# A change to a kernel

A Trainium2 kernel in Tile for eight cores. Each change is traced through the code before it is run; then its result is given, and at the end why.

## The reference

~~~python
import jax, jax.numpy as jnp
from jax import lax
import numpy as np
D_MODEL = 1024
BATCH = 1
SEQ = 512
DEPTH = 1
CHUNK = 64
EPS = 1e-6
D_MIX = D_MODEL
ATT_HEADS = 8
ATT_KV_HEADS = 2
ATT_HEAD_DIM = 64
ATT_REP = ATT_HEADS // ATT_KV_HEADS
WINDOW = 128
WIN_CHUNKS = WINDOW // CHUNK
ATT_WIDTH = ATT_HEADS * ATT_HEAD_DIM
KV_WIDTH = ATT_KV_HEADS * ATT_HEAD_DIM
SGU_WIDTH = D_MIX - ATT_WIDTH
SGU_GROUPS = 4
SGU_GROUP_DIM = SGU_WIDTH // SGU_GROUPS
SGU_LEN = 128
IN_WIDTH = ATT_WIDTH + 2 * KV_WIDTH + 2 * SGU_WIDTH
PEER_HEADS = 8
N_KEYS = 128
N_EXPERTS = N_KEYS * N_KEYS
PEER_TOPK = 16
D_KEY = 256
D_HALF = D_KEY // 2
PEER_TOKEN_BLOCK = 128
kernel_name = "hybrid_swa_sink_gmlp_peer_block"
def _rms_norm(x, g):
    x32 = x.astype(jnp.float32)
    y = x32 * lax.rsqrt(jnp.mean(x32 * x32, axis=-1, keepdims=True) + EPS)
    return y.astype(x.dtype) * g
def _layer_norm(x, g):
    x32 = x.astype(jnp.float32)
    mu = jnp.mean(x32, axis=-1, keepdims=True)
    var = jnp.mean(jnp.square(x32 - mu), axis=-1, keepdims=True)
    return ((x32 - mu) * lax.rsqrt(var + EPS)).astype(x.dtype) * g
def _modulate(h, shift, scale):
    return h * (1 + scale[:, None, :]) + shift[:, None, :]
def _window_sink_attention(q, k, v, sinks):
    B, S = q.shape[:2]
    nc = S // CHUNK
    pad = WIN_CHUNKS - 1
    qc = q.reshape(B, nc, CHUNK, ATT_KV_HEADS, ATT_REP, ATT_HEAD_DIM)
    def band(t):
        t = t.reshape(B, nc, CHUNK, ATT_KV_HEADS, ATT_HEAD_DIM)
        t = jnp.pad(t, ((0, 0), (pad, 0), (0, 0), (0, 0), (0, 0)))
        return jnp.concatenate([t[:, i:i + nc] for i in range(WIN_CHUNKS)], axis=2)
    kb, vb = band(k), band(v)
    scores = jnp.einsum('bnqgrd,bnkgd->bngrqk', qc, kb).astype(jnp.float32) * (ATT_HEAD_DIM ** -0.5)
    key_chunk = jnp.arange(nc)[:, None] - pad + jnp.arange(WIN_CHUNKS * CHUNK)[None, :] // CHUNK
    valid = (key_chunk >= 0)[None, :, None, None, None, :]
    scores = jnp.where(valid, scores, jnp.finfo(jnp.float32).min)
    sink = jnp.broadcast_to(sinks.astype(jnp.float32).reshape(1, 1, ATT_KV_HEADS, ATT_REP, 1, 1),
                            scores.shape[:-1] + (1,))
    probs = jax.nn.softmax(jnp.concatenate([scores, sink], axis=-1), axis=-1)[..., :-1]
    out = jnp.einsum('bngrqk,bnkgd->bnqgrd', probs.astype(v.dtype), vb)
    return out.reshape(B, S, ATT_WIDTH)
def _spatial_gating(u, v, w_s, b_s, g_norm):
    B, S = u.shape[:2]
    nb = S // SGU_LEN
    vn = _layer_norm(v, g_norm).reshape(B, nb, SGU_LEN, SGU_GROUPS, SGU_GROUP_DIM)
    pos_chunk = jnp.arange(SGU_LEN) // CHUNK
    mask = pos_chunk[None, :] <= pos_chunk[:, None]
    w = jnp.where(mask[None], w_s, 0)
    mixed = jnp.einsum('gij,bnjgc->bnigc', w, vn) + b_s.T[None, None, :, :, None]
    return u * mixed.reshape(B, S, SGU_WIDTH)
def _peer(h, w_query, sub_keys, expert_down, expert_up):
    B, S, D = h.shape
    T = B * S
    xt = h.reshape(T, D)
    q = (xt @ w_query).reshape(T, PEER_HEADS, 2, D_HALF)
    s = jnp.einsum('thpd,hpnd->thpn', q, sub_keys).astype(jnp.float32)
    top_s, top_i = lax.top_k(s, PEER_TOPK)
    cand = (top_s[:, :, 0, :, None] + top_s[:, :, 1, None, :]).reshape(T, PEER_HEADS, PEER_TOPK * PEER_TOPK)
    best_s, best_c = lax.top_k(cand, PEER_TOPK)
    i1 = jnp.take_along_axis(top_i[:, :, 0], best_c // PEER_TOPK, axis=-1)
    i2 = jnp.take_along_axis(top_i[:, :, 1], best_c % PEER_TOPK, axis=-1)
    ids = (i1 * N_KEYS + i2).reshape(T, PEER_HEADS * PEER_TOPK)
    gates = jax.nn.softmax(best_s, axis=-1).reshape(T, PEER_HEADS * PEER_TOPK).astype(h.dtype)
    nb = T // PEER_TOKEN_BLOCK
    def block(args):
        xb, idb, gb = args
        a = jnp.einsum('tkd,td->tk', expert_down[idb], xb)
        act = jax.nn.gelu(a.astype(jnp.float32), approximate=False).astype(xb.dtype) * gb
        return jnp.einsum('tk,tkd->td', act, expert_up[idb])
    y = lax.map(block, (xt.reshape(nb, PEER_TOKEN_BLOCK, D),
                        ids.reshape(nb, PEER_TOKEN_BLOCK, -1),
                        gates.reshape(nb, PEER_TOKEN_BLOCK, -1)))
    return y.reshape(B, S, D)
def setup_float32(seed: int = 0) -> dict:
    key = jax.random.key(0)
    ks = jax.random.split(key, 20)
    D = D_MODEL
    nrm = lambda k, shape, s: jax.random.normal(k, shape, jnp.float32) * s
    gain = lambda k: 1.0 + nrm(k, (DEPTH, D), 0.05)
    return {
        "x": nrm(ks[0], (BATCH, SEQ, D), 1.0),
        "c": nrm(ks[1], (BATCH, D), 1.0),
        "w_ada": nrm(ks[2], (DEPTH, D, 6 * D), 0.5 * D ** -0.5),
        "b_ada": nrm(ks[3], (DEPTH, 6 * D), 0.01),
        "g_pre_mix": gain(ks[4]),
        "g_post_mix": gain(ks[5]),
        "g_pre_ffn": gain(ks[6]),
        "g_post_ffn": gain(ks[7]),
        "w_in": nrm(ks[8], (DEPTH, D, IN_WIDTH), D ** -0.5),
        "attn_sinks": nrm(ks[9], (DEPTH, ATT_HEADS), 1.0),
        "sgu_norm": 1.0 + nrm(ks[10], (DEPTH, SGU_WIDTH), 0.05),
        "sgu_w": nrm(ks[11], (DEPTH, SGU_GROUPS, SGU_LEN, SGU_LEN), SGU_LEN ** -0.5),
        "sgu_b": 1.0 + nrm(ks[12], (DEPTH, SGU_GROUPS, SGU_LEN), 0.1),
        "w_out": nrm(ks[13], (DEPTH, D_MIX, D), D_MIX ** -0.5),
        "peer_query": nrm(ks[14], (DEPTH, D, PEER_HEADS * D_KEY), D ** -0.5),
        "peer_keys": nrm(ks[15], (DEPTH, PEER_HEADS, 2, N_KEYS, D_HALF), D_HALF ** -0.5),
        "peer_down": nrm(ks[16], (DEPTH, N_EXPERTS, D), D ** -0.5),
        "peer_up": nrm(ks[17], (DEPTH, N_EXPERTS, D), D ** -0.5),
    }
def reference_float32(x, c, w_ada, b_ada, g_pre_mix, g_post_mix, g_pre_ffn, g_post_ffn, w_in, attn_sinks,
              sgu_norm, sgu_w, sgu_b, w_out, peer_query, peer_keys, peer_down, peer_up):
    c_act = jax.nn.silu(c)
    o1 = ATT_WIDTH
    o2 = o1 + KV_WIDTH
    o3 = o2 + KV_WIDTH
    o4 = o3 + SGU_WIDTH
    for l in range(DEPTH):
        mod = c_act @ w_ada[l] + b_ada[l]
        sh1, sc1, gt1, sh2, sc2, gt2 = jnp.split(mod, 6, axis=-1)
        h = _modulate(_rms_norm(x, g_pre_mix[l]), sh1, sc1)
        z = h @ w_in[l]
        q, k, v, su, sv = jnp.split(z, [o1, o2, o3, o4], axis=-1)
        a_out = _window_sink_attention(q, k, v, attn_sinks[l])
        b_out = _spatial_gating(jax.nn.gelu(su, approximate=False), jax.nn.gelu(sv, approximate=False),
                                sgu_w[l], sgu_b[l], sgu_norm[l])
        mix = jnp.concatenate([a_out, b_out], axis=-1) @ w_out[l]
        x = x + gt1[:, None, :] * _rms_norm(mix, g_post_mix[l])
        h = _modulate(_rms_norm(x, g_pre_ffn[l]), sh2, sc2)
        y = _peer(h, peer_query[l], peer_keys[l], peer_down[l], peer_up[l])
        x = x + gt2[:, None, :] * _rms_norm(y, g_post_ffn[l])
    return x
_drawn_inputs = setup_float32
def setup_float32(seed=0):
    import zlib
    import numpy as np
    out = dict(_drawn_inputs(seed))
    spreads = {}
    factors = {'g_post_ffn': 4.136, 'attn_sinks': 4.288}
    for name, (base, spread) in spreads.items():
        noise = np.random.default_rng([zlib.crc32(name.encode()), seed]).standard_normal(out[name].shape)
        drawn = base * np.exp(spread * noise) if base else spread * noise
        out[name] = __import__('jax').numpy.asarray(drawn.astype(out[name].dtype))
    for name, factor in factors.items():
        out[name] = (out[name] * factor).astype(out[name].dtype)
    return out
def setup_inputs():
    return {k: jnp.asarray(v).astype(jnp.bfloat16) for k, v in setup_float32(0).items()}
def reference(**inputs):
    out = reference_float32(**{k: v.astype(jnp.float32) for k, v in inputs.items()})
    return jax.tree.map(lambda v: v.astype(jnp.bfloat16), out)
~~~

## The kernel

This version passes the check below. Parts that the changes do not touch are left out, as marked.

~~~python
import numpy as np
import ml_dtypes
from contextlib import ExitStack
import concourse.bass as bass
import concourse.tile as tile
from concourse import mybir
F32 = mybir.dt.float32
BF = mybir.dt.bfloat16
F16 = mybir.dt.float16
I32 = mybir.dt.int32
ACT = mybir.ActivationFunctionType
ALU = mybir.AluOpType
AX = mybir.AxisListType
ET = mybir.EngineType
CORES = ("core_a", "core_b", "hbm")
GROUPS = [list(range(8))]
EPS = 1e-6
MAGIC = 8388608.0
NLE = "natural_log_exp_and_others"
def input_shard_spec():
    return {
        "sgu_w": (None, None, "hbm", None),
        "sgu_b": (None, None, "hbm"),
        "peer_query": (None, None, CORES),
        "peer_keys": (None, CORES, None, None, None),
        "peer_down": (None, CORES, None),
        "peer_up": (None, CORES, None),
    }
def kernel(tc, ins, outs):
    nc = tc.nc
    out = outs[0]
    flags_np = np.zeros((8, 128, 4), np.float32)
    for r in range(8):
        flags_np[r, :, 0] = r % 2
        flags_np[r, :, 1] = -1e30 if r == 0 else 0.0
    flags_d = nc.inline_tensor(flags_np, name="flags_c")
    p_, c_, q_ = np.ogrid[:128, :4, :64]
    sel_d = nc.inline_tensor((q_ == p_ % 16 * 4 + c_).astype(ml_dtypes.bfloat16).reshape(128, 256), name="sel_c")
    blk_np = np.zeros((128, 192), np.float32)
    blk_np[:, 0:128] = np.arange(128)[:, None] // 8 == np.arange(128)[None] // 8
    blk_np[0:64, 128:192] = np.arange(64)[:, None] // 4 == np.arange(64)[None] // 4
    blk_d = nc.inline_tensor(blk_np, name="blk_c")
    sy, sc, gp, ve, te = nc.sync, nc.scalar, nc.gpsimd, nc.vector, nc.tensor
    pid = gp.partition_id()
    spid = sy.partition_id()
    with ExitStack() as stack:
        cst = stack.enter_context(tc.tile_pool(name="cst", bufs=1))
        psum = stack.enter_context(tc.tile_pool(name="psum", bufs=8, space=bass.MemoryType.PSUM))
        stack.enter_context(tc.manual_schedule(engines={ET.PE, ET.DVE, ET.Activation, ET.Pool, ET.SP}))
        def ps(name, dt=F32):
            return psum.tile([128, 512 if dt == F32 else 1024], dt, tag="ps", name=name)
        def T(pool, name, shape, dt, **kw):
            return pool.tile(shape, dt, name=name, **kw)
        downT = T(cst, "downT", [128, 8, 2048], BF)
        wq = T(cst, "wq", [128, 8, 256], BF)
        keysT = T(cst, "keysT", [128, 2, 128], BF)
        hall = [T(cst, f"hall{hf}", [128, 8, 4, 64], BF) for hf in range(2)]
        lall = T(cst, "lall", [128, 8, 8, 64], BF)
        ident = T(cst, "ident", [128, 128], F32)
        identb = T(cst, "identb", [128, 128], BF)
# ... lines 61 to 66 left out
        onesb = T(cst, "onesb", [128, 128], BF)
        epsT = T(cst, "epsT", [128, 1], F32)
        flags = T(cst, "flags", [128, 4], F32)
        modall = T(cst, "modall", [128, 48], F32)
        modc = T(cst, "modc", [128, 48], F32)
        pc = T(cst, "pc", [128, 84], F32)
        scr = T(cst, "scr", [1, 8], F32)
        scrb = T(cst, "scrb", [1, 8], BF)
        gg2 = T(cst, "gg2", [128, 8], F32)
        x1T = T(cst, "x1T", [128, 8, 64], F32)
        h2h = [T(cst, f"h2h{hf}", [128, 4, 64], BF) for hf in range(2)]
        h2l = T(cst, "h2l", [128, 8, 64], BF)
        x1f = T(cst, "x1f", [128, 3, 128], F32)
        ggf = T(cst, "ggf", [128, 128], F32)
        ggl = T(cst, "ggl", [64, 256], F32)
        fs = ExitStack()
        fr = fs.enter_context(tc.tile_pool(name="front", bufs=1))
# ... lines 84 to 86 left out
        ADA = ((0, 3), (24, 2), (40, 1))
# ... lines 88 to 93 left out
        modl = [T(cst if e == 2 else fr, f"modl{e}", [128, n], F32) for e, (_, n) in enumerate(ADA)]
# ... lines 95 to 97 left out
        wo = ins["w_out"][0]
        def load_ada(e):
            c0, n = ADA[e]
            for k0 in (0, 4):
                sy.dma_start(out=w_ada[e][:, k0:k0 + 4, :],
                             in_=wa[:, k0:k0 + 4, bass.ds(spid * (n * 128) + c0 * 128, n * 128)])
        def load_wi(w, k0, k1, c0, c1):
            sy.dma_start(out=w[:, k0:k1, :], in_=wi[:, k0:k1, c0:c1])
        load_wi(wi_sv, 0, 4, 1280, 1792)
        wsn = T(fr, "wsn", [64, 4, 128], BF)
        wsl = T(fr, "wsl", [64, 4, 64], BF)
        sgw = ins["sgu_w"][0].rearrange("g i j -> i g j")
        sy.dma_start(out=wsn[:, :, 64:128], in_=sgw[:, :, bass.ds((spid % 2) * 64, 64)])
        load_ada(0)
        load_wi(wi_sv, 4, 8, 1280, 1792)
        sy.dma_start(out=flags[:], in_=flags_d[bass.ds(spid, 1), :, :].rearrange("o p f -> (o p) f"))
        for i, nm in enumerate(("g_pre_mix", "g_post_mix", "g_pre_ffn", "g_post_ffn")):
            sy.dma_start(out=prow[i * 8:i * 8 + 8, :], in_=col(ins[nm][0]))
        load_wi(wi_qkv, 0, 2, 0, 768)
        dns = []
        def load_down(n):
            for _ in range(n):
                e = len(dns)
                if e >= 8:
                    return
                dn = T(cst, f"dn{e}", [128, 2, 1024], BF, tag="dn", bufs=5)
                sy.dma_start(out=dn[:], in_=ins["peer_down"][0, e * 256:e * 256 + 256, :].rearrange(
                    "(a p) d -> p a d", p=128))
                dns.append(dn)
        sc.dma_start(out=crow[:], in_=col(ins["c"][0]))
        sc.dma_start(out=prow[36:84, :], in_=col(ins["b_ada"][0]))
        sc.dma_start(out=prow[32:36, :], in_=col(ins["sgu_norm"][0]))
        gp.dma_start(out=xt[64:128, :], in_=ins["x"][0, bass.ds(pid * 64, 64), :])
        gp.dma_start(out=xt[0:64, :], in_=ins["x"][0, bass.ds(((pid + 7) % 8) * 64, 64), :])
        gp.iota(iotai[:], [[1, 128]], base=0, channel_multiplier=0)
        iotap = T(fr, "iotap", [128, 1], I32)
        gp.iota(iotap[:], [[1, 1]], base=0, channel_multiplier=1)
        bB = T(fr, "bB", [128, 4, 64], BF)
        gp.dma_start(out=bB[:], in_=ins["sgu_b"][0].unsqueeze(0).broadcast_to([128, 4, 64]))
        sinkb = T(fr, "sinkb", [128, 4], BF)
        for b in range(2):
            gp.dma_start(out=sinkb[64 * b:64 * b + 64, :],
                         in_=ins["attn_sinks"][0:1, 4 * b:4 * b + 4].broadcast_to([64, 4]))
        gp.dma_start(out=wsl[:], in_=sgw[:, :, 0:64])
        qbd = T(fr, "qbd", [128, 4, 128], F16)
        gp.memset(qbd[:], 0.0)
        mrow = T(fr, "mrow", [1, 4, 128], BF)
        gp.memset(mrow[:], 0.0)
        ve.memset(onesf[:], 1.0)
        ve.memset(onesb[:], 1.0)
# ... lines 148 to 150 left out
        sc.preload_act_table_set(NLE)
        def warm(n):
            pj = ps("pj")
            for _ in range(n):
                te.matmul(pj[:], onesb[:], junk[:], start=True, stop=True)
# ... lines 156 to 175 left out
        ve.tensor_copy(iotab[:], iotai[:])
        def mod_local(e):
            n = ADA[e][1]
            pm = ps("pm")
            pm3 = pm[:, 0:2 * n].rearrange("p (j e) -> p j e", e=2)
            for j in range(n):
                for k in range(8):
                    te.matmul(pm3[:, j, :], w_ada[e][:, k, j * 128:j * 128 + 128], cb[:, k, :],
                              start=(k == 0), stop=(k == 7))
            return pm3
        def mod_send(e, pm3):
            c0, n = ADA[e]
            ve.tensor_reduce(modl[e][:], pm3[:], AX.X, ALU.add)
            if e < 2:
                sy.dma_start(out=scr[:, e:e + 1], in_=modl[e][0:1, 0:1])
            dst = modall[:, c0:c0 + 8 * n].rearrange("p (r j) -> p r j", r=8)
            with tc.collective(replica_groups=GROUPS, shared_outs=[dst], sems=1, stream=f"mod{e}") as cc:
                inc = cc.remote_dma_broadcast_einops(dst, modl[e][:], remote_sem=cc.sems[0],
                                                     repeat="R p f -> S p R f")
                cc.wait_inc(cc.sems[0], inc, acquire=[dst])
        def mod_add(e):
            c0, n = ADA[e]
            s = slice(c0, c0 + 8 * n)
            ve.tensor_tensor(modc[:, s], modall[:, s], pc[:, 36 + c0:36 + c0 + 8 * n], ALU.add)
# ... lines 200 to 209 left out
        dg = T(fr, "dg", [128, 128], F32)
# ... lines 211 to 214 left out
        sy.dma_start(out=wi_su[:], in_=wi[:, :, 768:1280])
        load_ada(1)
        for n0, n1 in ((0, 512), (512, 768), (768, 1024)):
# ... lines 218 to 244 left out
        xT = T(fr, "xT", [128, 8, 64], F32)
        sc.copy(xT[:], pxT3[:, :, 64:128])
        sqx = T(fr, "sqx", [128, 8, 64], BF)
        sc.activation(sqx[:], xT[:], ACT.Square)
        ve.tensor_tensor(gg1[:], modc[:, 16:24], pc[:, 8:16], ALU.mult)
        ve.tensor_scalar(wsn[:, :, 0:64], wsl[:], flags[0:64, 0:1], None, ALU.mult)
        ve.tensor_scalar(mrow[:, :, 0:64], mrow[:, :, 64:128], flags[0:1, 1:2], None, ALU.add)
        sink = T(fr, "sink", [128, 4], F32)
        ve.tensor_copy(sink[:], sinkb[:])
        nsink = T(fr, "nsink", [128, 4], F32)
        ve.tensor_scalar(nsink[:], sinkb[:], -1.0, None, ALU.mult)
        def proj_tok(dst, w):
            for k in range(8):
                te.matmul(dst, h1[:, k, :], w(k), start=(k == 0), stop=(k == 7))
        def proj_col(dst, w, t0):
            for k in range(8):
                te.matmul(dst, w(k), h1[:, k, t0:128], start=(k == 0), stop=(k == 7))
        state = {"i": 0}
        pds = {}
        def dtrans(n):
            for _ in range(n):
                i1 = state["i"]
                if i1 >= 16:
                    return
                state["i"] += 1
                pd = pds[i1] = ps("pd", BF)
                for k in range(8):
                    te.transpose(pd[:, k * 128:k * 128 + 128], dns[i1 // 2][:, i1 % 2, k * 128:k * 128 + 128],
                                 identb[:])
        def dcopy(i1, eng):
            dst = downT[:, :, i1 * 128:i1 * 128 + 128]
            src = pds.pop(i1)[:].rearrange("p (k e) -> p k e", k=8)
            if eng is sc:
                sc.copy(dst, src)
            else:
                ve.tensor_copy(dst, src)
# ... lines 281 to 285 left out
        pws = ps("pws", BF)
        for g in range(4):
            te.transpose(pws[:, g * 64:g * 64 + 64], wsn[:, g, :], identb[0:64, 0:64])
        wsT = T(fr, "wsT", [128, 4, 64], BF)
        ve.tensor_copy(wsT[:], pws[:, 0:256].rearrange("p (g i) -> p g i", g=4))
        wqp = T(fr, "wqp", [128, 8, 4, 2, 64], BF)
        KS = ((0, 6), (6, 8))
# ... lines 293 to 309 left out
        for i in range(4):
            for b in range(2):
                r = slice(64 * b, 64 * b + 64)
                ve.tensor_scalar(qbd[r, i, r], pqs[i][r, 0:64], 0.125, None, ALU.mult)
        vv = T(fr, "vv", [128, 128], F16)
        sc.copy(vv[:], pv[:, 0:128])
        st = T(fr, "st", [128, 12], F32)
        ve.bn_stats(st[:, 0:6], gv[:])
        ve.bn_aggr(st[:, 6:8], st[:, 0:6])
        sc.activation(st[:, 8:9], st[:, 7:8], ACT.Ln, bias=epsT[:])
        sc.activation(st[:, 9:10], st[:, 8:9], ACT.Exp, scale=-0.5)
        pS = ps("pS")
        pS3 = pS[:].rearrange("p (i k) -> p i k", i=4)
# ... lines 323 to 339 left out
        px3 = ps("px3")
# ... lines 341 to 352 left out
        mod_send(1, pm1)
        ch = ExitStack()
        cch = ch.enter_context(tc.collective(replica_groups=GROUPS, sems=3, stream="h2",
                                             shared_outs=[hall[0][:], hall[1][:], lall[:]]))
        load_down(4)
        s3 = T(fr, "s3", [128, 64], F32)
        ve.tensor_copy(s3[:], px3[:, 0:64])
        ve.tensor_tensor(am[:, 6, :], am[:, 3, :], am[:, 5, :], ALU.add)
        ve.reciprocal(am[:, 7, :], am[:, 6, :])
        pn = T(fr, "pn", [128, 4, 128], F16)
# ... lines 363 to 372 left out
        PT = T(fr, "PT", [128, 2, 4, 64], F16)
# ... lines 374 to 377 left out
        for b in range(2):
            r = slice(64 * b, 64 * b + 64)
            te.matmul(pO[r, 0:256], vv[:, r], PT[:, b].rearrange("p i q -> p (i q)"), start=True, stop=True)
        warm(1)
        ve.tensor_copy(cat[:, 0:4, :], pO[:, 0:256].rearrange("p (i q) -> p i q", i=4))
        bc8 = lambda ap: ap.unsqueeze(2).broadcast_to([128, ap.shape[1], 64])
        bct = lambda ap: ap.unsqueeze(1).broadcast_to([128, 4, 64])
        H = (slice(0, 4), slice(4, 8))
        rst = T(fr, "rst", [128, 6, 64], F32)
        comb = T(fr, "comb", [128, 8, 3, 64], BF)
        mixg = T(fr, "mixg", [128, 8, 64], F32)
        mg2 = T(fr, "mg2", [128, 8, 64], F32)
        xg2 = T(fr, "xg2", [128, 8, 64], F32)
        tmp = T(fr, "tmp", [128, 8, 64], F32)
        tmp2 = T(fr, "tmp2", [128, 8, 64], F32)
# ... lines 393 to 395 left out
        pss1 = ps("pss1")
        for n0, n1 in ((0, 4), (4, 6), (6, 8)):
# ... lines 398 to 412 left out
        for hf in range(2):
            gp.tensor_tensor(xg2[:, H[hf]], xT[:, H[hf]], bc8(gs2[:, H[hf]]), ALU.mult)
        ve.tensor_tensor(mg2[:, H[0]], mixg[:, H[0]], bc8(gs2[:, H[0]]), ALU.mult)
        gp.tensor_tensor(mg2[:, H[1]], mixg[:, H[1]], bc8(gs2[:, H[1]]), ALU.mult)
        r1 = rst[:, 0, :]
        r2 = rst[:, 1, :]
        sc.activation(r1, pss1[:, 0:64], ACT.Ln, scale=1.0 / 1024, bias=epsT[:])
        sc.activation(r1, r1, ACT.Exp, scale=-0.5)
        dtrans(2)
        dcopy(0, sc)
        dtrans(6)
        ve.tensor_tensor(rst[:, 2, :], r1, pss1[:, 64:128], ALU.mult)
        ve.scalar_tensor_tensor(rst[:, 3, :], pss1[:, 128:192], 2.0, rst[:, 2, :], ALU.mult, ALU.add)
        ve.tensor_tensor(rst[:, 4, :], rst[:, 3, :], r1, ALU.mult)
        ve.tensor_tensor(rst[:, 5, :], rst[:, 4, :], s3[:], ALU.add)
        sc.activation(r2, rst[:, 5, :], ACT.Ln, scale=1.0 / 1024, bias=epsT[:])
        sc.activation(r2, r2, ACT.Exp, scale=-0.5)
        for i1 in range(1, 8):
            dcopy(i1, sc)
        def gather(dst, src, i):
            inc = cch.remote_dma_broadcast_einops(
                dst[:].rearrange("p r k t -> p r (k t)"), src.rearrange("p k t -> p (k t)"),
                remote_sem=cch.sems[i], repeat="R p f -> S p R f")
            cch.wait_inc(cch.sems[i], inc, acquire=[dst[:]])
        for hf in range(2):
            h = H[hf]
            ve.tensor_tensor(tmp[:, h], mg2[:, h], bct(r1), ALU.mult)
            ve.tensor_tensor(tmp[:, h], tmp[:, h], xg2[:, h], ALU.add)
            ve.tensor_tensor(tmp2[:, h], tmp[:, h], bct(r2), ALU.mult)
            ve.tensor_tensor(h2h[hf][:], tmp2[:, h], bc8(sh2[:, h]), ALU.add)
            gather(hall[hf], h2h[hf][:], hf)
            if hf == 0:
                sy.dma_start(out=scrb[:, 2:3], in_=h2h[0][0:1, 0, 0:1])
                load_down(1)
        sy.dma_start(out=scrb[:, 0:1], in_=h2h[1][0:1, 0, 0:1])
        sy.dma_start(out=keysn[:], in_=ins["peer_keys"][0, 0].rearrange("q n d -> n q d"))
        sy.dma_start(out=wq[:], in_=ins["peer_query"][0].rearrange("(k p) n -> p k n", p=128))
        for hf in range(2):
            ve.tensor_tensor(h2[:, H[hf]], tmp2[:, H[hf]], bc8(sh2[:, H[hf]]), ALU.add)
            ve.tensor_tensor(h2l[:, H[hf]], h2[:, H[hf]], h2h[hf][:], ALU.subtract)
        gather(lall, h2l[:], 2)
        ch.close()
        sy.dma_start(out=scrb[:, 1:2], in_=lall[0:1, 0, 0, 0:1])
        load_ada(2)
        load_down(4)
        for hf in range(2):
            h = H[hf]
            ve.tensor_tensor(tmp[:, h], mixg[:, h], bct(r1), ALU.mult)
            ve.tensor_tensor(x1T[:, h], tmp[:, h], xT[:, h], ALU.add)
        x1p = T(cst, "x1p", [128, 4, 16, 8], F32)
        ve.tensor_copy(x1p[:].rearrange("p m j c -> p c m j"), x1T[:].rearrange("p c (m j) -> p c m j", m=4))
        fs.close()
        bk = stack.enter_context(tc.tile_pool(name="back", bufs=1))
        up = T(bk, "up", [128, 16, 1024], BF)
        ga = T(bk, "ga", [128, 16, 512], BF)
        for hh in range(4):
            sy.dma_start(out=up[:, hh * 4:hh * 4 + 4, :],
                         in_=ins["peer_up"][0, hh * 512:hh * 512 + 512, :].rearrange("(a p) d -> p a d", p=128))
        sy.dma_start(out=selb[:], in_=sel_d[:, :].rearrange("p (c q) -> p c q", c=4))
        sy.dma_start(out=blk[:], in_=blk_d[:, :])
        def a_part(pa, i1, hf):
            for k in range(4):
                te.matmul(pa[:].rearrange("p (r t) -> p r t", r=8),
                          downT[:, hf * 4 + k, i1 * 128:i1 * 128 + 128], hall[hf][:, :, k, :],
                          start=(hf == 0 and k == 0), stop=(hf == 1 and k == 3))
        def a_tile(i1):
            pa = ps("pa")
            a_part(pa, i1, 0)
            a_part(pa, i1, 1)
            sc.activation(ga[:, i1, :], pa[:], ACT.Gelu)
        sc.preload_act_table(ACT.Gelu)
        pas = [ps("pa") for _ in range(3)]
        for i1 in range(3):
            a_part(pas[i1], i1, 0)
        for i1 in range(3):
            a_part(pas[i1], i1, 1)
            sc.activation(ga[:, i1, :], pas[i1][:], ACT.Gelu)
        pkt = ps("pkt", BF)
        for j in range(2):
            te.transpose(pkt[:, j * 128:j * 128 + 128], keysn[:, j, :], identb[:])
        ve.tensor_copy(keysT[:], pkt[:, 0:256].rearrange("p (a n) -> p a n", a=2))
        def a_next(i1):
            nxt = state["i"]
            dtrans(1)
            a_tile(i1)
            if nxt < 16:
                dcopy(nxt, sc)
        qh = T(bk, "qh", [128, 2, 512], BF)
        ql = T(bk, "ql", [128, 2, 512], BF)
        pqs = [ps("pqq") for _ in range(2)]
        for e, hf in ((0, 0), (0, 1), (1, 0), (1, 1)):
            for k in range(8):
                hx = lall[:, :, k, :] if e else hall[k // 4][:, :, k % 4, :]
                te.matmul(pqs[hf][:].rearrange("p (r t) -> p r t", r=8), wq[:, k, hf * 128:hf * 128 + 128],
                          hx, start=(e == 0 and k == 0), stop=(e == 1 and k == 7))
        for hf in range(2):
            sc.copy(qh[:, hf, :], pqs[hf][:])
            ve.tensor_tensor(ql[:, hf, :], pqs[hf][:], qh[:, hf, :], ALU.subtract)
        sp = T(bk, "sp", [128, 4, 2, 128], F32, tag="act", bufs=2)
        L = T(bk, "L", [128, 2, 4, 2, 16], F32)
        sp2 = T(bk, "sp2", [128, 4, 2, 128], F32, tag="act", bufs=2)
        for hf in range(2):
            if hf:
                a_next(3)
            pss = ps("pss")
            for tt in range(4):
                for e, q in enumerate((qh, ql)):
                    te.matmul(pss[:, tt * 128:tt * 128 + 128], q[:, hf, tt * 128:tt * 128 + 128], keysT[:, hf, :],
                              start=(e == 0), stop=(e == 1))
            ve.scalar_tensor_tensor(sp[:, :, hf, :].bitcast(I32),
# ... lines 523 to 539 left out
        for a, nb in ((0, 16), (1, 8), (2, 5), (3, 4), (4, 3)):
# ... lines 541 to 553 left out
        for m in range(3):
            te.transpose(px1[:, m * 128:m * 128 + 128], x1p[:, m].rearrange("p j c -> p (j c)"), ident[:])
        sc.copy(x1f[:], px1[:, 0:384].rearrange("p (m d) -> p m d", m=3))
        a_next(4)
        sc.preload_act_table_set(NLE)
        ex = T(bk, "ex", [128, 4, 50], F32)
        sc.activation(ex[:], dlt[:], ACT.Exp)
        sc.preload_act_table(ACT.Gelu)
        top = T(bk, "top", [128, 4, 16], F32)
# ... lines 563 to 575 left out
        Z = T(bk, "Z", [128, 2, 4], F32)
# ... lines 577 to 581 left out
        K = T(bk, "K", [128, 4, 16], F32)
# ... lines 583 to 597 left out
        ve.tensor_scalar(cint[:, 1], cint[:, 0], 7, None, ALU.logical_shift_right)
        ve.tensor_scalar(cint[:, 2], cint[:, 0], 127, None, ALU.bitwise_and)
        ve.tensor_tensor(sel3[:, :, 2, :], g0[:], Z[:, 1, :].unsqueeze(2).broadcast_to([128, 4, 16]), ALU.mult)
        ve.tensor_copy(sel3[:, :, 0:2, :].rearrange("p t v j -> p v t j"), cint[:, 1:3])
        a_next(5)
        a_next(6)
        a_next(7)
        a_next(8)
        pT = ps("pT")
        for tt in range(4):
# ... lines 608 to 612 left out
        with tc.collective(replica_groups=GROUPS, shared_outs=[pkr[:]], sems=1, stream="pk") as cc:
            inc = cc.remote_dma_broadcast_einops(pkr[:], pks[:], remote_sem=cc.sems[0],
                                                 rearrange="R (v j) (S t) -> S (R j) v t", sizes={"j": 16})
            cc.wait_inc(cc.sems[0], inc, acquire=[pkr[:]])
        grecv = []
        iota16 = T(bk, "iota16", [128, 128, 16], BF)
        gp.tensor_copy(iota16[:], iotab[:].unsqueeze(2).broadcast_to([128, 128, 16]))
        ohs = {}
        def hots(m):
            o2 = T(cst, f"o2_{m}", [128, 128, 16], BF, tag="dn", bufs=5)
            o1 = T(cst, f"o1_{m}", [128, 128, 16], BF, tag="dn", bufs=5)
            pick = lambda v: pkr[:, v, m * 16:m * 16 + 16].unsqueeze(1).broadcast_to([128, 128, 16])
            ve.tensor_tensor(o2[:], iota16[:], pick(1), ALU.is_equal)
            ve.tensor_tensor(o1[:], iota16[:], pick(0), ALU.is_equal)
            ve.tensor_tensor(o1[:], o1[:], pick(2), ALU.mult)
            ohs[m] = (o1, o2)
        def gates(m):
            gs = T(bk, f"gs{m}", [128, 128, 16], BF, tag="gs", bufs=2)
            gr = T(bk, f"gr{m}", [128, 8, 16, 16], BF)
# ... lines 632 to 639 left out
            with tc.collective(replica_groups=GROUPS, shared_outs=[gr[:]], sems=1, stream=f"g{m}") as cc:
                inc = cc.remote_dma_broadcast_einops(
                    gr[:].rearrange("p r i t -> p r (i t)"), gs[:].rearrange("p (s i) t -> p s (i t)", s=8),
                    remote_sem=cc.sems[0], rearrange="R p S f -> S p R f")
                cc.wait_inc(cc.sems[0], inc, acquire=[gr[:]])
            grecv.append(gr)
        yrecvs = []
        def acts(m):
            act = T(bk, f"act{m}", [128, 16, 8, 16], BF, tag="act", bufs=2)
            for i0, i2 in ((0, 12), (12, 16)) if m == 0 else ((0, 16),):
                ve.tensor_tensor(
                    act[:, i0:i2], ga[:, i0:i2].rearrange("p i (r t) -> p i r t", r=8)[:, :, :, m * 16:m * 16 + 16],
                    grecv[m][:, :, i0:i2].rearrange("p r i t -> p i r t"), ALU.mult)
            return act
        def y_tile(m, act, n0, n1, ysend, mid, eng=sc):
            py = ps("py")
            for i1 in range(16):
                te.matmul(py[:, 0:n1 - n0], act[:, i1].rearrange("p r t -> p (r t)"), up[:, i1, n0:n1],
                          start=(i1 == 0), stop=(i1 == 15))
                if i1 in mid:
                    mid[i1]()
            if eng is sc:
                sc.copy(ysend[:, n0:n1], py[:, 0:n1 - n0])
            else:
                ve.tensor_copy(ysend[:, n0:n1], py[:, 0:n1 - n0])
        def y_send(m, ysend, n0, n1):
            if m < 3:
                dst, src, pat = yrecvs[m][:], ysend[:], "R (S j) (c n) -> S (j c) R n"
            else:
                dst, src, pat = yrecvs[m][:, n0:n1], ysend[:, n0:n1], "R (S j) n -> S (R j) n"
            with tc.collective(replica_groups=GROUPS, shared_outs=[dst], sems=1, stream=f"y{m}_{n0}") as cc:
                kw = {"sizes": {"c": 8}} if m < 3 else {}
                inc = cc.remote_dma_broadcast_einops(dst, src, remote_sem=cc.sems[0], rearrange=pat, **kw)
                cc.wait_inc(cc.sems[0], inc, acquire=[dst])
        fsd = {}
        lay = {}
        def late():
            pxl = lay["x"] = ps("pxl")
            pgl = ps("pgl")
            for h in range(2):
                for dst, src in ((pgl, gge[:]), (pxl, x1p[:, 3])):
                    src4 = src.rearrange("p j (c h) -> p h j c", h=2)[:, h]
                    tmpc = T(bk, f"tc{h}{len(lay)}", [128, 64], F32, tag="tc", bufs=4)
                    lay[(h, len(lay))] = tmpc
                    ve.tensor_copy(tmpc[:].rearrange("p (j c) -> p j c", j=16), src4)
                    te.transpose(dst[0:64, h * 128:h * 128 + 128], tmpc[:], ident[:])
            sc.copy(ggl[:], pgl[0:64, 0:256])
        def final_a(m):
            yrecv = yrecvs[m]
            fsm = T(bk, f"fsm{m}", [128, 4], F32)
# ... lines 690 to 706 left out
        def final_b(m):
# ... lines 708 to 714 left out
            sc.activation(fsm[0:n, 2:3], fsm[0:n, 1:2], ACT.Exp, scale=-0.5)
            fin = T(bk, f"fin{m}", [n, w], BF, tag=f"fin{n}", bufs=2 if m < 3 else 1)
            ve.scalar_tensor_tensor(fin[:], fy[:], fsm[0:n, 2:3], x1f[:, m, :] if m < 3 else lay["x"][0:64, 0:256],
                                    ALU.mult, ALU.add)
            if m < 3:
                fall = T(bk, f"fall{m}", [128, 8, 128], BF, tag="fall", bufs=2)
            else:
                fall = T(bk, f"fall{m}", [128, 8, 256], BF, tag="gs", bufs=2)[0:64]
            with tc.collective(replica_groups=GROUPS, shared_outs=[fall[:]], sems=1, stream=f"f{m}") as cc:
                inc = cc.remote_dma_broadcast_einops(fall[:], fin[:], remote_sem=cc.sems[0],
                                                     repeat="R p n -> S p R n")
                cc.wait_inc(cc.sems[0], inc, acquire=[fall[:]])
            dst = out[0].rearrange("(r m j) (c d) -> m (j c) r d", m=4, j=16, c=nb)[m]
            sy.dma_start(out=dst, in_=fall[:])
        hots(0)
        pm2 = mod_local(2)
        a_next(9)
        a_next(10)
        hots(1)
# ... lines 734 to 747 left out
        for m in range(4):
# ... lines 749 to 765 left out
                y_tile(m, act, 512, 1024, ysend, {})
                y_send(m, ysend, 0, 1024)
            else:
                y_tile(m, act, 512, 768, ysend, {})
                y_send(m, ysend, 0, 768)
                y_tile(m, act, 768, 896, ysend, {}, ve)
                y_tile(m, act, 896, 1024, ysend, {})
# ... lines 773 to 777 left out
~~~

## The check

Each version is built for the chip and then run in the instruction-level simulator with its race detector on. The run must end, and the outputs must be finite and agree with the reference within bounds. A version can fail by a data race, a semaphore race, a deadlock, NaN or inf, wrong values, a read of memory that it has not written, or a refusal by the build. The simulator fills memory that was never written with NaN and refuses most reads of bytes that still belong to an earlier tile. Tile gives a tile its slot at its first write; tiles of one tag take their slots in the order in which the code first writes them, while other ready work may be reordered; a deadlock over slots is found when the kernel is built.

## Change 1, to the kernel above

~~~diff
--- before.py
+++ after.py
@@ -33,6 +33,7 @@
     for r in range(8):
         flags_np[r, :, 0] = r % 2
         flags_np[r, :, 1] = -1e30 if r == 0 else 0.0
+        flags_np[r, :, 2] = (r + 1) % 2
     flags_d = nc.inline_tensor(flags_np, name="flags_c")
     p_, c_, q_ = np.ogrid[:128, :4, :64]
     sel_d = nc.inline_tensor((q_ == p_ % 16 * 4 + c_).astype(ml_dtypes.bfloat16).reshape(128, 256), name="sel_c")
@@ -54,7 +55,8 @@
         downT = T(cst, "downT", [128, 8, 2048], BF)
         wq = T(cst, "wq", [128, 8, 256], BF)
         keysT = T(cst, "keysT", [128, 2, 128], BF)
-        hall = [T(cst, f"hall{hf}", [128, 8, 4, 64], BF) for hf in range(2)]
+        HK = (3, 5)
+        hall = [T(cst, f"hall{hf}", [128, 8, HK[hf], 64], BF) for hf in range(2)]
         lall = T(cst, "lall", [128, 8, 8, 64], BF)
         ident = T(cst, "ident", [128, 128], F32)
         identb = T(cst, "identb", [128, 128], BF)
@@ -74,7 +76,7 @@
         scrb = T(cst, "scrb", [1, 8], BF)
         gg2 = T(cst, "gg2", [128, 8], F32)
         x1T = T(cst, "x1T", [128, 8, 64], F32)
-        h2h = [T(cst, f"h2h{hf}", [128, 4, 64], BF) for hf in range(2)]
+        h2h = [T(cst, f"h2h{hf}", [128, HK[hf], 64], BF) for hf in range(2)]
         h2l = T(cst, "h2l", [128, 8, 64], BF)
         x1f = T(cst, "x1f", [128, 3, 128], F32)
         ggf = T(cst, "ggf", [128, 128], F32)
@@ -105,9 +107,9 @@
             sy.dma_start(out=w[:, k0:k1, :], in_=wi[:, k0:k1, c0:c1])
         load_wi(wi_sv, 0, 4, 1280, 1792)
         wsn = T(fr, "wsn", [64, 4, 128], BF)
-        wsl = T(fr, "wsl", [64, 4, 64], BF)
+        wsr = T(fr, "wsr", [64, 4, 128], BF)
         sgw = ins["sgu_w"][0].rearrange("g i j -> i g j")
-        sy.dma_start(out=wsn[:, :, 64:128], in_=sgw[:, :, bass.ds((spid % 2) * 64, 64)])
+        sy.dma_start(out=wsr[:], in_=sgw)
         load_ada(0)
         load_wi(wi_sv, 4, 8, 1280, 1792)
         sy.dma_start(out=flags[:], in_=flags_d[bass.ds(spid, 1), :, :].rearrange("o p f -> (o p) f"))
@@ -115,15 +117,11 @@
             sy.dma_start(out=prow[i * 8:i * 8 + 8, :], in_=col(ins[nm][0]))
         load_wi(wi_qkv, 0, 2, 0, 768)
         dns = []
-        def load_down(n):
-            for _ in range(n):
-                e = len(dns)
-                if e >= 8:
-                    return
-                dn = T(cst, f"dn{e}", [128, 2, 1024], BF, tag="dn", bufs=5)
-                sy.dma_start(out=dn[:], in_=ins["peer_down"][0, e * 256:e * 256 + 256, :].rearrange(
-                    "(a p) d -> p a d", p=128))
-                dns.append(dn)
+        def load_down(*parts):
+            for i in parts:
+                if i % 2 == 0:
+                    dns.append(T(cst, f"dn{i // 2}", [128, 2, 1024], BF, tag="dn", bufs=5))
+                sy.dma_start(out=dns[i // 2][:, i % 2, :], in_=ins["peer_down"][0, i * 128:i * 128 + 128, :])
         sc.dma_start(out=crow[:], in_=col(ins["c"][0]))
         sc.dma_start(out=prow[36:84, :], in_=col(ins["b_ada"][0]))
         sc.dma_start(out=prow[32:36, :], in_=col(ins["sgu_norm"][0]))
@@ -132,13 +130,13 @@
         gp.iota(iotai[:], [[1, 128]], base=0, channel_multiplier=0)
         iotap = T(fr, "iotap", [128, 1], I32)
         gp.iota(iotap[:], [[1, 1]], base=0, channel_multiplier=1)
-        bB = T(fr, "bB", [128, 4, 64], BF)
-        gp.dma_start(out=bB[:], in_=ins["sgu_b"][0].unsqueeze(0).broadcast_to([128, 4, 64]))
+        bB = T(fr, "bB", [128, 4, 64], F32)
+        brow = T(fr, "brow", [1, 4, 64], BF)
+        gp.dma_start(out=brow[:], in_=ins["sgu_b"][0:1])
         sinkb = T(fr, "sinkb", [128, 4], BF)
         for b in range(2):
             gp.dma_start(out=sinkb[64 * b:64 * b + 64, :],
                          in_=ins["attn_sinks"][0:1, 4 * b:4 * b + 4].broadcast_to([64, 4]))
-        gp.dma_start(out=wsl[:], in_=sgw[:, :, 0:64])
         qbd = T(fr, "qbd", [128, 4, 128], F16)
         gp.memset(qbd[:], 0.0)
         mrow = T(fr, "mrow", [1, 4, 128], BF)
@@ -247,7 +245,9 @@
         sqx = T(fr, "sqx", [128, 8, 64], BF)
         sc.activation(sqx[:], xT[:], ACT.Square)
         ve.tensor_tensor(gg1[:], modc[:, 16:24], pc[:, 8:16], ALU.mult)
-        ve.tensor_scalar(wsn[:, :, 0:64], wsl[:], flags[0:64, 0:1], None, ALU.mult)
+        ve.tensor_scalar(wsn[:], wsr[:], flags[0:64, 0:1], None, ALU.mult)
+        ve.scalar_tensor_tensor(wsn[:, :, 64:128], wsr[:, :, 0:64], flags[0:64, 2:3], wsn[:, :, 64:128],
+                                ALU.mult, ALU.add)
         ve.tensor_scalar(mrow[:, :, 0:64], mrow[:, :, 64:128], flags[0:1, 1:2], None, ALU.add)
         sink = T(fr, "sink", [128, 4], F32)
         ve.tensor_copy(sink[:], sinkb[:])
@@ -286,6 +286,8 @@
         pws = ps("pws", BF)
         for g in range(4):
             te.transpose(pws[:, g * 64:g * 64 + 64], wsn[:, g, :], identb[0:64, 0:64])
+        pb = ps("pb")
+        te.matmul(pb[:, 0:256], onesb[0:1, :], brow[:].rearrange("p g t -> p (g t)"), start=True, stop=True)
         wsT = T(fr, "wsT", [128, 4, 64], BF)
         ve.tensor_copy(wsT[:], pws[:, 0:256].rearrange("p (g i) -> p g i", g=4))
         wqp = T(fr, "wqp", [128, 8, 4, 2, 64], BF)
@@ -313,6 +315,7 @@
                 ve.tensor_scalar(qbd[r, i, r], pqs[i][r, 0:64], 0.125, None, ALU.mult)
         vv = T(fr, "vv", [128, 128], F16)
         sc.copy(vv[:], pv[:, 0:128])
+        sc.copy(bB[:], pb[:, 0:256].rearrange("p (g t) -> p g t", g=4))
         st = T(fr, "st", [128, 12], F32)
         ve.bn_stats(st[:, 0:6], gv[:])
         ve.bn_aggr(st[:, 6:8], st[:, 0:6])
@@ -354,9 +357,9 @@
         ch = ExitStack()
         cch = ch.enter_context(tc.collective(replica_groups=GROUPS, sems=3, stream="h2",
                                              shared_outs=[hall[0][:], hall[1][:], lall[:]]))
-        load_down(4)
+        load_down(*range(9))
         s3 = T(fr, "s3", [128, 64], F32)
-        ve.tensor_copy(s3[:], px3[:, 0:64])
+        ve.tensor_scalar(s3[:], px3[:, 0:64], 1024.0, None, ALU.add)
         ve.tensor_tensor(am[:, 6, :], am[:, 3, :], am[:, 5, :], ALU.add)
         ve.reciprocal(am[:, 7, :], am[:, 6, :])
         pn = T(fr, "pn", [128, 4, 128], F16)
@@ -381,8 +384,8 @@
         warm(1)
         ve.tensor_copy(cat[:, 0:4, :], pO[:, 0:256].rearrange("p (i q) -> p i q", i=4))
         bc8 = lambda ap: ap.unsqueeze(2).broadcast_to([128, ap.shape[1], 64])
-        bct = lambda ap: ap.unsqueeze(1).broadcast_to([128, 4, 64])
-        H = (slice(0, 4), slice(4, 8))
+        bct = lambda ap, n: ap.unsqueeze(1).broadcast_to([128, n, 64])
+        H = (slice(0, HK[0]), slice(HK[0], 8))
         rst = T(fr, "rst", [128, 6, 64], F32)
         comb = T(fr, "comb", [128, 8, 3, 64], BF)
         mixg = T(fr, "mixg", [128, 8, 64], F32)
@@ -416,18 +419,18 @@
         gp.tensor_tensor(mg2[:, H[1]], mixg[:, H[1]], bc8(gs2[:, H[1]]), ALU.mult)
         r1 = rst[:, 0, :]
         r2 = rst[:, 1, :]
-        sc.activation(r1, pss1[:, 0:64], ACT.Ln, scale=1.0 / 1024, bias=epsT[:])
-        sc.activation(r1, r1, ACT.Exp, scale=-0.5)
+        sc.activation(rst[:, 2, :], pss1[:, 0:64], ACT.Ln, scale=1.0 / 1024, bias=epsT[:])
+        sc.activation(r1, rst[:, 2, :], ACT.Exp, scale=-0.5)
+        sc.activation(rst[:, 3, :], rst[:, 2, :], ACT.Exp, scale=-1.0)
         dtrans(2)
         dcopy(0, sc)
-        dtrans(6)
-        ve.tensor_tensor(rst[:, 2, :], r1, pss1[:, 64:128], ALU.mult)
-        ve.scalar_tensor_tensor(rst[:, 3, :], pss1[:, 128:192], 2.0, rst[:, 2, :], ALU.mult, ALU.add)
-        ve.tensor_tensor(rst[:, 4, :], rst[:, 3, :], r1, ALU.mult)
-        ve.tensor_tensor(rst[:, 5, :], rst[:, 4, :], s3[:], ALU.add)
+        dtrans(7)
+        ve.scalar_tensor_tensor(rst[:, 4, :], pss1[:, 64:128], 2.0, r1, ALU.mult, ALU.mult)
+        ve.scalar_tensor_tensor(rst[:, 3, :], rst[:, 3, :], -1024 * EPS, s3[:], ALU.mult, ALU.add)
+        ve.tensor_tensor(rst[:, 5, :], rst[:, 4, :], rst[:, 3, :], ALU.add)
         sc.activation(r2, rst[:, 5, :], ACT.Ln, scale=1.0 / 1024, bias=epsT[:])
         sc.activation(r2, r2, ACT.Exp, scale=-0.5)
-        for i1 in range(1, 8):
+        for i1 in range(1, 9):
             dcopy(i1, sc)
         def gather(dst, src, i):
             inc = cch.remote_dma_broadcast_einops(
@@ -436,14 +439,14 @@
             cch.wait_inc(cch.sems[i], inc, acquire=[dst[:]])
         for hf in range(2):
             h = H[hf]
-            ve.tensor_tensor(tmp[:, h], mg2[:, h], bct(r1), ALU.mult)
+            ve.tensor_tensor(tmp[:, h], mg2[:, h], bct(r1, HK[hf]), ALU.mult)
             ve.tensor_tensor(tmp[:, h], tmp[:, h], xg2[:, h], ALU.add)
-            ve.tensor_tensor(tmp2[:, h], tmp[:, h], bct(r2), ALU.mult)
+            ve.tensor_tensor(tmp2[:, h], tmp[:, h], bct(r2, HK[hf]), ALU.mult)
             ve.tensor_tensor(h2h[hf][:], tmp2[:, h], bc8(sh2[:, h]), ALU.add)
             gather(hall[hf], h2h[hf][:], hf)
             if hf == 0:
                 sy.dma_start(out=scrb[:, 2:3], in_=h2h[0][0:1, 0, 0:1])
-                load_down(1)
+                load_down(9)
         sy.dma_start(out=scrb[:, 0:1], in_=h2h[1][0:1, 0, 0:1])
         sy.dma_start(out=keysn[:], in_=ins["peer_keys"][0, 0].rearrange("q n d -> n q d"))
         sy.dma_start(out=wq[:], in_=ins["peer_query"][0].rearrange("(k p) n -> p k n", p=128))
@@ -454,10 +457,10 @@
         ch.close()
         sy.dma_start(out=scrb[:, 1:2], in_=lall[0:1, 0, 0, 0:1])
         load_ada(2)
-        load_down(4)
+        load_down(*range(10, 16))
         for hf in range(2):
             h = H[hf]
-            ve.tensor_tensor(tmp[:, h], mixg[:, h], bct(r1), ALU.mult)
+            ve.tensor_tensor(tmp[:, h], mixg[:, h], bct(r1, HK[hf]), ALU.mult)
             ve.tensor_tensor(x1T[:, h], tmp[:, h], xT[:, h], ALU.add)
         x1p = T(cst, "x1p", [128, 4, 16, 8], F32)
         ve.tensor_copy(x1p[:].rearrange("p m j c -> p c m j"), x1T[:].rearrange("p c (m j) -> p c m j", m=4))
@@ -471,20 +474,20 @@
         sy.dma_start(out=selb[:], in_=sel_d[:, :].rearrange("p (c q) -> p c q", c=4))
         sy.dma_start(out=blk[:], in_=blk_d[:, :])
         def a_part(pa, i1, hf):
-            for k in range(4):
+            for k in range(HK[hf]):
                 te.matmul(pa[:].rearrange("p (r t) -> p r t", r=8),
-                          downT[:, hf * 4 + k, i1 * 128:i1 * 128 + 128], hall[hf][:, :, k, :],
-                          start=(hf == 0 and k == 0), stop=(hf == 1 and k == 3))
+                          downT[:, hf * HK[0] + k, i1 * 128:i1 * 128 + 128], hall[hf][:, :, k, :],
+                          start=(hf == 0 and k == 0), stop=(hf == 1 and k == HK[1] - 1))
         def a_tile(i1):
             pa = ps("pa")
             a_part(pa, i1, 0)
             a_part(pa, i1, 1)
             sc.activation(ga[:, i1, :], pa[:], ACT.Gelu)
         sc.preload_act_table(ACT.Gelu)
-        pas = [ps("pa") for _ in range(3)]
-        for i1 in range(3):
+        pas = [ps("pa") for _ in range(4)]
+        for i1 in range(4):
             a_part(pas[i1], i1, 0)
-        for i1 in range(3):
+        for i1 in range(4):
             a_part(pas[i1], i1, 1)
             sc.activation(ga[:, i1, :], pas[i1][:], ACT.Gelu)
         pkt = ps("pkt", BF)
@@ -502,7 +505,7 @@
         pqs = [ps("pqq") for _ in range(2)]
         for e, hf in ((0, 0), (0, 1), (1, 0), (1, 1)):
             for k in range(8):
-                hx = lall[:, :, k, :] if e else hall[k // 4][:, :, k % 4, :]
+                hx = lall[:, :, k, :] if e else (hall[0][:, :, k, :] if k < HK[0] else hall[1][:, :, k - HK[0], :])
                 te.matmul(pqs[hf][:].rearrange("p (r t) -> p r t", r=8), wq[:, k, hf * 128:hf * 128 + 128],
                           hx, start=(e == 0 and k == 0), stop=(e == 1 and k == 7))
         for hf in range(2):
@@ -513,7 +516,7 @@
         sp2 = T(bk, "sp2", [128, 4, 2, 128], F32, tag="act", bufs=2)
         for hf in range(2):
             if hf:
-                a_next(3)
+                a_next(4)
             pss = ps("pss")
             for tt in range(4):
                 for e, q in enumerate((qh, ql)):
@@ -554,7 +557,7 @@
         for m in range(3):
             te.transpose(px1[:, m * 128:m * 128 + 128], x1p[:, m].rearrange("p j c -> p (j c)"), ident[:])
         sc.copy(x1f[:], px1[:, 0:384].rearrange("p (m d) -> p m d", m=3))
-        a_next(4)
+        a_next(5)
         sc.preload_act_table_set(NLE)
         ex = T(bk, "ex", [128, 4, 50], F32)
         sc.activation(ex[:], dlt[:], ACT.Exp)
@@ -599,7 +602,6 @@
         ve.tensor_scalar(cint[:, 2], cint[:, 0], 127, None, ALU.bitwise_and)
         ve.tensor_tensor(sel3[:, :, 2, :], g0[:], Z[:, 1, :].unsqueeze(2).broadcast_to([128, 4, 16]), ALU.mult)
         ve.tensor_copy(sel3[:, :, 0:2, :].rearrange("p t v j -> p v t j"), cint[:, 1:3])
-        a_next(5)
         a_next(6)
         a_next(7)
         a_next(8)
@@ -667,10 +669,14 @@
                 dst, src, pat = yrecvs[m][:], ysend[:], "R (S j) (c n) -> S (j c) R n"
             else:
                 dst, src, pat = yrecvs[m][:, n0:n1], ysend[:, n0:n1], "R (S j) n -> S (R j) n"
-            with tc.collective(replica_groups=GROUPS, shared_outs=[dst], sems=1, stream=f"y{m}_{n0}") as cc:
-                kw = {"sizes": {"c": 8}} if m < 3 else {}
-                inc = cc.remote_dma_broadcast_einops(dst, src, remote_sem=cc.sems[0], rearrange=pat, **kw)
-                cc.wait_inc(cc.sems[0], inc, acquire=[dst])
+            if m < 3:
+                with tc.collective(replica_groups=GROUPS, shared_outs=[dst], sems=1, stream=f"y{m}") as cc:
+                    inc = cc.remote_dma_broadcast_einops(dst, src, remote_sem=cc.sems[0], rearrange=pat, sizes={"c": 8})
+                    cc.wait_inc(cc.sems[0], inc, acquire=[dst])
+            else:
+                cc, sem = lay["cc"], lay["cc"].sems[n0 > 0]
+                inc = cc.remote_dma_broadcast_einops(dst, src, remote_sem=sem, rearrange=pat)
+                cc.wait_inc(sem, inc, acquire=[dst])
         fsd = {}
         lay = {}
         def late():
@@ -716,16 +722,25 @@
             fin = T(bk, f"fin{m}", [n, w], BF, tag=f"fin{n}", bufs=2 if m < 3 else 1)
             ve.scalar_tensor_tensor(fin[:], fy[:], fsm[0:n, 2:3], x1f[:, m, :] if m < 3 else lay["x"][0:64, 0:256],
                                     ALU.mult, ALU.add)
+            dst = out[0].rearrange("(r m j) (c d) -> m (j c) r d", m=4, j=16, c=nb)[m]
             if m < 3:
                 fall = T(bk, f"fall{m}", [128, 8, 128], BF, tag="fall", bufs=2)
+                with tc.collective(replica_groups=GROUPS, shared_outs=[fall[:]], sems=1, stream=f"f{m}") as cc:
+                    inc = cc.remote_dma_broadcast_einops(fall[:], fin[:], remote_sem=cc.sems[0],
+                                                         repeat="R p n -> S p R n")
+                    cc.wait_inc(cc.sems[0], inc, acquire=[fall[:]])
+                sy.dma_start(out=dst, in_=fall[:])
             else:
-                fall = T(bk, f"fall{m}", [128, 8, 256], BF, tag="gs", bufs=2)[0:64]
-            with tc.collective(replica_groups=GROUPS, shared_outs=[fall[:]], sems=1, stream=f"f{m}") as cc:
-                inc = cc.remote_dma_broadcast_einops(fall[:], fin[:], remote_sem=cc.sems[0],
-                                                     repeat="R p n -> S p R n")
-                cc.wait_inc(cc.sems[0], inc, acquire=[fall[:]])
-            dst = out[0].rearrange("(r m j) (c d) -> m (j c) r d", m=4, j=16, c=nb)[m]
-            sy.dma_start(out=dst, in_=fall[:])
+                cc, fall = lay["cc"], lay["fall"]
+                for i in range(2):
+                    s = slice(32 * i, 32 * i + 32)
+                    inc = cc.remote_dma_broadcast_einops(fall[s], fin[s], remote_sem=cc.sems[2 + i],
+                                                         repeat="R p n -> S p R n")
+                    cc.wait_inc(cc.sems[2 + i], inc, acquire=[fall[s]])
+                for i in range(2):
+                    s = slice(32 * i, 32 * i + 32)
+                    sy.dma_start(out=dst[s], in_=fall[s])
+                lay["block"].close()
         hots(0)
         pm2 = mod_local(2)
         a_next(9)
@@ -766,6 +781,11 @@
                 y_tile(m, act, 512, 1024, ysend, {})
                 y_send(m, ysend, 0, 1024)
             else:
+                lay["fall"] = T(bk, "fall3", [128, 8, 256], BF, tag="gs", bufs=2)
+                lay["block"] = ExitStack()
+                lay["cc"] = lay["block"].enter_context(tc.collective(
+                    replica_groups=GROUPS, sems=4, stream="end",
+                    shared_outs=[yrecvs[3][:], lay["fall"][0:64]]))
                 y_tile(m, act, 512, 768, ysend, {})
                 y_send(m, ysend, 0, 768)
                 y_tile(m, act, 768, 896, ysend, {}, ve)
~~~

### Trace

1. Hunks in order.
 - `flags_np[r, :, 2]`: inline table column 2.
 - `HK = (3, 5)`: shapes of `hall`, `h2h`.
 - `wsr` replaces `wsl`; one DMA loads the whole `sgw`.
 - `load_down(*parts)`: 128-row halves, tag "dn", 5 slots.
 - `bB` becomes F32; `brow` [1,4,64] is added and a DMA removed.
 - `wsn` is built by two VectorE ops.
 - `pb`: one more tile of tag "ps" (8 banks), written by a K=1 matmul; ScalarE copies it to `bB`.
 - `load_down(*range(9))`; `s3` gains 1024.
 - `bct` takes n; `H` follows `HK`.
 - The `rst` chain is rewritten; `dtrans(7)`; copies 1 to 8.
 - `a_part`, four `pas`, `hx`, and the `a_next` calls shift by one.
 - `y_send`, `final_b` and the m = 3 branch share one collective with four semaphores.

2. Spatial weights. Does `wsn` hold the same values? Before, an odd core had columns 0:64 = w[0:64] and 64:128 = w[64:128]; an even core had 0 and w[0:64]. Now `wsr*flags[:,0]` gives all of w on odd cores and 0 on even cores, then `wsr[:, :, 0:64]*flags[:,2]` is added into 64:128: 0 on odd, w[0:64] on even. Column 2 is filled by `(r + 1) % 2` and loaded by the existing `flags` DMA. The in-place second op has identical addresses for input and output. The values are equal.

3. Bias. `brow` is [1,256]; `onesb[0:1, :]` is [1,128]; the product broadcasts 256 fp32 columns, 1 KiB of a bank, with `start=True`. `sc.copy(bB[:], pb[:, 0:256]...)` reads PSUM on ScalarE, which is legal. `pb` is held from after `pws` until that copy. The tiles taken meanwhile are in lines left out, so bank occupancy there cannot be counted. In the printed lines that copy needs nothing but `pb` and the `vv` copy ahead of it. The consumers of `bB` are also left out.

4. `dn` slots. `range(9)`: i=0 makes dn0, i=2 dn1, i=4 dn2, i=6 dn3, i=8 dn4 with half 0 only. `load_down(9)` fills dn4 half 1. `range(10, 16)` makes dn5 to dn7, which take the slots of dn0 to dn2, freed by transposes 0 to 5. `dtrans` reads `dns[i1 // 2][:, i1 % 2]`; i1=8 reads dn4 half 0, loaded by then. Does any transpose precede its half? i1=9 runs in `a_next(4)`, after `load_down(9)`. No.

5. PSUM banks at `dtrans(7)`. Live: `pss1`, pd1, then pd2 to pd8, nine tiles for eight banks. Does pd8 wait for ever? `pss1` is last read by `ve.scalar_tensor_tensor(rst[:, 4, :], pss1[:, 64:128], 2.0, r1, ...)`, which needs only `r1` from ScalarE. ScalarE makes `r1` before `dcopy(0, sc)`. So VectorE frees `pss1` without PE reaching pd8. A second exit is pd1 through `dcopy(1)`, which needs `r2` and so `rst[:, 5]`, neither from pd8. The build finds no cycle here.

6. The statistics. Call the columns of `pss1` A (0:64), B (64:128) and C (128:192). The old code computed `rst2 = r1*B`, `rst3 = 2*C + rst2`, `rst4 = rst3*r1`, `rst5 = rst4 + s3`, that is S = s3 + 2·r1·C + r1²·B, with r1 = (A/1024 + EPS)^-0.5. As the passing code is correct, with x1 = x + r1·mixg (from `tmp = mixg*r1`, `x1T = tmp + xT`), s3 is the sum of x², C the sum of x·mixg, B the sum of mixg², A the sum of mix².

7. New chain. `rst2` = ln(A/1024+EPS); `rst3 = exp(-rst2)` = r1². `rst4 = B*2*r1`. `rst3 = -1024*EPS*r1² + s3`, with `s3` now carrying +1024. So S' = sum x² + 2·r1·B + 1024·(1 − EPS·r1²). The last term equals r1²·A, since A = 1024·(1/r1² − EPS).

8. Do S and S' agree? Equality needs r1²·A + 2·r1·B = 2·r1·C + r1²·B. That would hold if column 64:128 were the cross sum and the gain-free square sum A could stand for the gained one. Does a hunk move the cross sum to 64:128? `comb` still has the shape `[128, 8, 3, 64]`; the lines that fill `comb` and multiply it into `pss1` lie between hunks and none alters them. So 64:128 still holds B and C is no longer read.

9. Does the gain cancel? `gg1 = modc[:, 16:24]*pc[:, 8:16]` is the gate gt1 times g_post_mix. gt1 comes from silu(c) against weights of scale 0.5·D^-0.5, so its typical size is about 0.3 and its square about 0.1. The true r1²·B is then about 100, while the new term is 1024. The cross term is replaced by a positive multiple of B. With sum x² near 1024, S is near 1100 and S' near 2050 or more.

10. Follow it on. `r2 = (S/1024+EPS)^-0.5` becomes roughly 0.7 of its value. `h2h[hf] = tmp2 + sh2` with `tmp2 = tmp*r2`, so h2 is shrunk against a fixed shift. It feeds queries, top-k, gates and the GELU arguments. The final norm removes a common factor of y, but not a changed choice of experts, softer gates or GELU at 0.7 of its argument. `g_post_ffn` has the factor 4.136, so this branch weighs heavily. S' is positive, so the logarithm stays finite: no NaN, and no unwritten read.

11. Split 3/5. `hall[0]` holds k 0..2 and `hall[1]` k 3..7. `a_part` uses `hf * HK[0] + k`: 0..2, then 3..7; stop at k=4 of hf=1. `hx` uses `k - HK[0]`: k=3 gives 0, k=7 gives 4. All inside the shapes. `bct(r1, HK[hf])` matches `H`.

12. Tile counting for `a_next`. After 9 transposes, `a_next(4)` transposes 9, then 5→10, 6→11, 7→12, 8→13, 9→14, 10→15. Tiles 0 to 3 come from `pas`, and none is skipped. The four `pas` need `downT` blocks 0 to 3, copied earlier.

13. End collective. `y_send` at m=3 uses `sems[n0 > 0]`; the call with n0=0 takes 0, and a later one is in lines left out. `final_b` uses sems 2 and 3 for rows 0:32 and 32:64. `fall3` is [128,8,256] bf16, 4096 bytes, the same as `gs`, and takes the slot freed by `gs2`. `final_a` and `gates` are partly left out. Nothing printed ties a wait to another's increment.

14. Weighing. The arithmetic of steps 7 to 9 is wrong on every schedule and independent of timing. The bank count around `pb` and the shared collective rest partly on unseen lines and show no fault in the printed ones. The forecast is that the run ends, with finite outputs that differ from the reference beyond the bounds, because `rst[:, 4, :]` reads the mixg square sum as a cross term and the square sum itself is replaced by 1024.

Verdict before the run: it gives wrong values (chance of passing: 6 in 100).

### Result

The version gave wrong values.

~~~text
AssertionError: relative error 3.586390e-01 > 2e-2
assert 0.35863900303048435 < 0.02
~~~

## Trying a fix

Steps 7 to 9 found it: the relative error 3.586390e-01 against 2e-2 follows from the `rst[:, 4, :]` line reading columns 64:128 instead of 128:192 and from 1024 standing for the gained square sum. The repair must supply both true terms.

~~~diff
--- before.py
+++ after.py
@@ -360,5 +360,5 @@
         load_down(*range(9))
         s3 = T(fr, "s3", [128, 64], F32)
-        ve.tensor_scalar(s3[:], px3[:, 0:64], 1024.0, None, ALU.add)
+        ve.tensor_copy(s3[:], px3[:, 0:64])
         ve.tensor_tensor(am[:, 6, :], am[:, 3, :], am[:, 5, :], ALU.add)
         ve.reciprocal(am[:, 7, :], am[:, 6, :])
@@ -426,6 +426,7 @@
         dcopy(0, sc)
         dtrans(7)
-        ve.scalar_tensor_tensor(rst[:, 4, :], pss1[:, 64:128], 2.0, r1, ALU.mult, ALU.mult)
-        ve.scalar_tensor_tensor(rst[:, 3, :], rst[:, 3, :], -1024 * EPS, s3[:], ALU.mult, ALU.add)
+        ve.scalar_tensor_tensor(rst[:, 4, :], pss1[:, 128:192], 2.0, r1, ALU.mult, ALU.mult)
+        ve.tensor_tensor(rst[:, 3, :], rst[:, 3, :], pss1[:, 64:128], ALU.mult)
+        ve.tensor_tensor(rst[:, 3, :], rst[:, 3, :], s3[:], ALU.add)
         ve.tensor_tensor(rst[:, 5, :], rst[:, 4, :], rst[:, 3, :], ALU.add)
         sc.activation(r2, rst[:, 5, :], ACT.Ln, scale=1.0 / 1024, bias=epsT[:])
~~~

The chain now gives s3 + 2·r1·C + r1²·B, the passing kernel's sum, with r1² still taken from `exp(-rst2)`. Each new VectorE op has at most one PSUM input, and both need only ScalarE results made before `dcopy(0, sc)`, so `pss1` is freed and the bank order stays live. The remaining risk is a second wrong value hidden in the bias, the 3/5 split or the end collective, though their printed lines agree. Chance of passing: 90 in 100.

The patched version passed the check.

The pass confirms that restoring both terms cures the fault, with no order added beyond the data's own; the patched version was not run on a chip. It gives up the folding of the square sum into 1024, and the chain has four VectorE operations where the change had two after the activations and one more for the sum. The forecast's "both need only ScalarE results" holds for the two operations that read `pss1`; a third also reads `s3`. Both terms were restored in one run, so it does not show how much of the error each made.

## Why change 1 failed

The rule comes from the code: a rewritten sum must keep the old one's value, given what the accumulator columns hold. The passing kernel's polynomial in `r1` fixes their roles, since `x1T` is `mixg`·r1 + `xT`: its linear term takes 128:192 and its quadratic term 64:128. Before the change each term read its own column. A chip would compute the same wrong sum, because the fault is arithmetic in the code.

The trace in hindsight. Steps 6 to 9 decided it, and they hold: they expanded both chains and showed that no printed hunk moved the cross sum into 64:128. Recounted: nine tiles in step 5 (`pss1` and pd1 to pd8), 4096 bytes for `fall3` and for `gs`, transposes 9 to 15 for the seven `a_next` calls.

The patched version keeps the bias matmul, the `wsr` build, the 3/5 split, the half loads, `dtrans(7)`, the shifted tiles and the four-semaphore collective, so the check accepts those together.

Steps 3 and 13 rested partly on left-out lines. So did the meaning that step 6 gave to the columns, which it inferred from the old formula, because the lines that fill `comb` and `pss1` are not printed. Also, step 9's sizes were estimates from the input spreads, which no run measured.

To carry over. When a sum of squares is rewritten with fewer terms, expand the old and new formulas over the same accumulator columns. Where a term reads another column than before, check that the diff also changes what fills that column. Where a constant replaces a term, check that a constant such as 1024 stands for the sum with its gain.
